# A change to a kernel

A Trainium2 kernel in raw Bass. Each change is traced through the code before it is run; then its result is given, and at the end why.

## The inputs

From the reference program:

~~~python
D_MODEL = 1024
BATCH = 1
SEQ = 256
DEPTH = 2
ATT_HEADS = 8
ATT_HEAD_DIM = 64
ATT_WIDTH = ATT_HEADS * ATT_HEAD_DIM
DILATED_PATTERNS = ((128, 1), (512, 4), (2048, 16))
ATT_BLOCK = 128
ROPE_THETA = 500000.0
ROPE_DIM = ATT_HEAD_DIM // 4
MLSTM_HEADS = 4
MLSTM_HEAD_DIM = 128
MLSTM_WIDTH = MLSTM_HEADS * MLSTM_HEAD_DIM
MLSTM_CHUNK = 64
CONV_WIDTH = 4
FORGET_BIAS = 3.0
D_FF = 4 * D_MODEL
NORM_EPS = 1e-6
COL_AQ = 0
COL_AK = COL_AQ + ATT_WIDTH
COL_AV = COL_AK + ATT_WIDTH
COL_MQ = COL_AV + ATT_WIDTH
COL_MK = COL_MQ + MLSTM_WIDTH
COL_MV = COL_MK + MLSTM_WIDTH
COL_MO = COL_MV + MLSTM_WIDTH
COL_MI = COL_MO + MLSTM_WIDTH
COL_MF = COL_MI + MLSTM_HEADS
COL_GA = COL_MF + MLSTM_HEADS
COL_GB = COL_GA + D_MODEL
D_IN = COL_GB + D_MODEL
N_BRANCH = 4
BRANCH_W = 256
GM_GROUPS = 4
GM_CHUNK = 128
GM_GD = BRANCH_W // GM_GROUPS
POOL_WINDOWS = (2, 4, 8, 16)
POOL_GD = BRANCH_W // len(POOL_WINDOWS)
ATT_HEADS_2 = 4
ATT_HD = BRANCH_W // ATT_HEADS_2
IDX_HD = 32
def setup_inputs(seed=0):
    out = dict(first_inputs(seed))
    for name, value in second_inputs(seed + 1).items():
        if name != "x":
            out[name + "_2"] = value
    return out
def setup_inputs(seed=0):
    import zlib
    import numpy as np
    out = dict(_drawn_inputs(seed))
    spreads = {}
    factors = {'gm_v_g_2': 3.214, 'conv_ln_b_2': 4.981, 'conv_b_2': 3.331, 'conv_ln_g_2': 2.841}
    for name, (base, spread) in spreads.items():
        noise = np.random.default_rng([zlib.crc32(name.encode()), seed]).standard_normal(out[name].shape)
        drawn = base * np.exp(spread * noise) if base else spread * noise
        out[name] = __import__('jax').numpy.asarray(drawn.astype(out[name].dtype))
    for name, factor in factors.items():
        out[name] = (out[name] * factor).astype(out[name].dtype)
    return out
~~~

## The kernel

This version passes the check below. Parts that the changes do not touch are left out, as marked.

~~~python
import math
from contextlib import ExitStack
import numpy as np
import concourse.bass as bass
from concourse import mybir
from concourse.alu_op_type import AluOpType as ALU
F32, F32R, I32 = mybir.dt.float32, mybir.dt.float32r, mybir.dt.int32
ACT = mybir.ActivationFunctionType
AX = mybir.AxisListType
P = 128
SEQ, DM, DEPTH = 256, 1024, 2
TT = SEQ // P
# ... lines 13 to 28 left out
FF_B = 11
# ... lines 30 to 33 left out
KB_ID, KB_ADD, KB_CNT, KB_TRI, KB_ONE, KB_END = np.cumsum([0, P, 3 * P, 2 * SEQ, P, P])
# ... lines 35 to 38 left out
CARRIED.update(xT_done="qkT_done", uv_done="yaT_done", hT_done="hnT_done", rbc_done="nm_done", up0_done="s_done",
               xH_ready="qkF_ready", x_ready="ya_split", nH_ready="yaH_ready", n_ready="yb_split")
class Signal:
    def __init__(self, sem, per, start=0):
        self.sem, self.per, self.start = sem, per, start
    def at(self, layer, n):
        return layer * self.per + (self.start + n)
# ... lines 46 to 49 left out
        self.sem, self.per, self.n = sem, per, 0
# ... lines 51 to 53 left out
    def at(self, layer, later=0):
        return layer * self.per + (self.n - later)
class Stream:
# ... lines 57 to 59 left out
    def count(self, layer, c, trips=0):
        return (layer * (self.per // SLOTS) + trips) * SLOTS + (self.base + c + 1)
    def results(self, layer, c, trips=0):
        return self.count(layer, c, trips) + SLOTS
# ... lines 64 to 85 left out
        ins = dve.scalar_tensor_tensor(y, t, -1.5, y, ALU.add, ALU.mult)
# ... lines 87 to 91 left out
def split_high(k, act, st, layer, c, trips=0):
    s = c % SLOTS
    act.wait_ge(k.raw_loaded[s], st.loads(layer, c, trips))
    act.wait_ge(k.chunk_done, st.count(layer, c, trips))
    act.activation(k.w_hi[:, s, :], k.raw[:, s, :], ACT.Copy).then_inc(k.hi_ready, 1)
def split_low(k, dve, st, layer, c, trips=0):
    s = c % SLOTS
    dve.wait_ge(k.hi_ready, st.count(layer, c, trips))
# ... lines 100 to 107 left out
    def upto(self, c):
        while self.next <= c:
            self.split(*self.args, self.next)
            self.next += 1
# ... lines 112 to 115 left out
def f_chunk(k, pe, c, banks, rows, act, pairs_ready=None, tiles=2):
# ... lines 117 to 119 left out
    for bank, kts in zip(banks, rows):
        for n in range(tiles):
            out = k.ps[:, bank, n * SEQ:(n + 1) * SEQ]
            for i, kt in enumerate(kts):
# ... lines 124 to 126 left out
                end = product(pe, out, (hi[:, kt, cols], lo[:, kt, cols]), act(kt), i == 0, i == len(kts) - 1)
    end.then_inc(k.chunk_done, 1)
def f_pair(k, pe, c, bank, ready=None):
# ... lines 130 to 132 left out
    for n in range(2):
        both = k.ps[:, bank + n, :].rearrange("p (a n) -> p a n", a=2)
        high = k.ps[:, bank + n, 0:SEQ]
        cols = slice(n * P, (n + 1) * P)
        for kt in range(KT):
# ... lines 138 to 146 left out
def halves(k, bank):
    return k.ps[:, bank:bank + 2, :].rearrange("p b (a n) -> p b n a", a=2)
def t_last(k, pe, chunks, out, part_done=None):
    for tt in range(TT):
        for n, (c, act) in enumerate(chunks):
# ... lines 152 to 165 left out
def t_chunk(k, pe, c, kts, cols, act, out, first, end, tile_done=None, between=None, part_done=None, enter=None):
    s = c % SLOTS
    w = CH // len(kts)
    hi = k.w_hi[:, s, :].rearrange("p (k n) -> p k n", k=len(kts))
    lo = k.w_lo[:, s, :].rearrange("p (k n) -> p k n", k=len(kts))
    step = min(cols, 512)
    for tt in range(TT):
        for h in range(max(1, cols // 512)):
            for i, kt in enumerate(kts):
# ... lines 175 to 178 left out
                ins = product(pe, out(tt, h), a, b, first and i == 0, end and i == len(kts) - 1)
# ... lines 180 to 191 left out
def split_high_half(k, act, st, layer, c, h):
    s = c % SLOTS
    cols = slice(h * CH // 2, (h + 1) * CH // 2)
    if h == 0:
        act.wait_ge(k.raw_loaded[s], st.loads(layer, c))
        act.wait_ge(k.chunk_done, st.count(layer, c))
    ins = act.activation(k.w_hi[:, s, cols], k.raw[:, s, cols], ACT.Copy)
    if h == 0:
        ins.then_inc(k.half_high, 1)
    else:
        ins.then_inc(k.hi_ready, 1)
def split_low_half(k, dve, st, layer, c, h, n):
    s = c % SLOTS
    cols = slice(h * CH // 2, (h + 1) * CH // 2)
    if h == 0:
        dve.wait_ge(k.half_high, n)
    else:
        dve.wait_ge(k.hi_ready, st.count(layer, c))
    ins = dve.tensor_tensor(k.w_lo[:, s, cols], k.raw[:, s, cols], k.w_hi[:, s, cols].bitcast(F32), ALU.subtract)
    if h == 1:
        ins.then_inc(k.lo_ready, 1)
def residual(k, dve, st, layer, c, n, scale, between=None):
    for tt in range(TT):
# ... lines 215 to 236 left out
def raw_transpose(k, pe, layer, n, stage):
    for b in range(4):
        if b % 2 == 0:
            pe.wait_ge(k.x_new.sem, k.x_new.at(layer, 4 * n + 3 + b // 2))
        for kk in range(2):
            for tt in range(TT):
                kt = 2 * b + kk
                ins = pe.transpose(k.ps[:, 4 + b, kk * SEQ + tt * P:kk * SEQ + (tt + 1) * P],
                                   k.x[:, tt, kt * P:(kt + 1) * P], k.ident)
        ins.then_inc(k.nT_done.sem, 1)
def scaled_transpose(k, pe, layer, stage):
    for b in range(4):
# ... lines 249 to 252 left out
        for kk in range(2):
            for tt in range(TT):
                kt = 2 * b + kk
                ins = pe.transpose(k.ps[:, 4 + b, kk * SEQ + tt * P:kk * SEQ + (tt + 1) * P],
                                   k.xs[:, tt, kt * P:(kt + 1) * P], k.ident)
# ... lines 258 to 277 left out
def first_block(nc, k, d, sems, block):
    with ExitStack() as ctx:
        def sb(name, shape, dt=F32):
            return ctx.enter_context(nc.sbuf_tensor(name, shape, dt))
        def sig(name, per, start=0):
            k.signals[name] = Signal(sems.enter_context(nc.semaphore("a_" + name)), per, start)
            return k.signals[name]
        st = Stream(0, CA)
        consts = k.consts
        k.ident = consts[:, KA_ID:KA_FREQ]
# ... lines 288 to 421 left out
        def _(act):
# ... lines 423 to 427 left out
            for l in range(DEPTH):
# ... lines 429 to 484 left out
                def gate_in(i, ahead=True):
                    c = 13 + i
                    act.wait_ge(k.chunk_done, st.results(l, c))
                    for n in range(2):
                        f = 2 * i + n
                        out = mo[:, f, :] if i < 2 else gates[:, f - 4, :]
                        ins = act.activation(out, k.ps[:, i % 2, n * SEQ:(n + 1) * SEQ], ACT.Tanh,
                                             bias=par[:, PA_BMO + f:PA_BMO + f + 1], scale=0.5)
                    ins.then_inc(f_evicted.sem, 1)
                    if ahead:
                        high.upto(c + 3)
                high.upto(15)
                gate_in(0)
                gate_in(1)
# ... lines 499 to 506 left out
                gate_in(2)
                soft(1)
                gate_in(3)
# ... lines 510 to 514 left out
                gate_in(4)
                def weights_T(i):
                    act.wait_ge(pT_done.sem, pT_done.at(l, i + 1))
                    for n, b in enumerate(((4, 5), (6, 7), (4, 5))[i]):
# ... lines 519 to 528 left out
                gate_in(5)
                weights_T(1)
                gate_in(6)
                weights_T(2)
                gate_in(7)
                act.wait_ge(yb_ready.sem, yb_ready.at(l, 1))
                act.activation(yH[:, 4:8, :].rearrange("p f n -> p (f n)"), hn[:, :], ACT.Copy).then_inc(ybH_ready.sem, 1)
                gate_in(8, False)
# ... lines 537 to 541 left out
                gate_in(9)
# ... lines 543 to 569 left out
        def _(dve):
# ... lines 571 to 605 left out
            for l in range(DEPTH):
# ... lines 607 to 612 left out
                if l == 0:
                    dve.wait_ge(k.hi_ready, st.count(0, 0))
# ... lines 615 to 629 left out
                for n in range(4):
# ... lines 631 to 648 left out
                    if n == 1:
# ... lines 650 to 652 left out
                        for tt in range(TT):
                            q1, q2 = qk_tok[:, tt, :, 0:RH], qk_tok[:, tt, :, RH:2 * RH]
                            cs, sn = mid(cos[:, tt, :], 2 * AH), mid(sin[:, tt, :], 2 * AH)
                            for i, (a, b) in enumerate(((q1, cs), (q2, sn), (q2, cs), (q1, sn))):
# ... lines 657 to 714 left out
                def masked(qt):
                    dve.wait_ge(sc_done.sem, sc_done.at(l, 2 - qt))
                    n = (qt + 1) * P
                    lo, banks = (0, slice(2, 4)) if qt == 0 else (P, slice(4, 8))
                    src = k.ps[:, banks, :].rearrange("p b (h n) -> p (b h) n", n=n)
# ... lines 720 to 861 left out
        def _(pe):
# ... lines 863 to 865 left out
            for l in range(DEPTH):
# ... lines 867 to 872 left out
                for n in range(4):
                    for half in range(2):
                        c = 2 * n + half
                        def enter(pair):
                            if (l, c, pair) == (0, 0, 0):
                                pe.wait_ge(half0_low.sem, 1)
                            else:
                                pe.wait_ge(k.lo_ready, st.count(l, c))
                            pe.wait_ge(k.a_ready.sem, k.a_ready.at(l, 2 * c + pair + 1))
                        if n >= 2:
                            pe.wait_ge(k.lo_ready, st.count(l, c))
# ... lines 884 to 892 left out
                for b in range(4):
                    for n in range(2):
                        for tt in range(TT):
                            f = 2 * b + n
                            ins = pe.transpose(k.ps[:, 4 + b, n * SEQ + tt * P:n * SEQ + (tt + 1) * P], qk_tok[:, tt, 2 * f:2 * f + 2, :].rearrange("p h d -> p (h d)"), k.ident)
                    ins.then_inc(qkT_done.sem, 1)
                def feature(i, c):
                    pe.wait_ge(k.lo_ready, st.count(l, c))
# ... lines 901 to 907 left out
                pe.wait_ge(k.lo_ready, st.count(l, 12))
# ... lines 909 to 931 left out
                for i, row in enumerate((1, 3)):
                    for tt in range(TT):
                        ins = pe.transpose(k.ps[:, 6, (2 * i + tt) * MH:(2 * i + tt + 1) * MH], g_rows[:, row, tt * P:(tt + 1) * P], k.ident[0:MH, 0:MH])
# ... lines 935 to 954 left out
                def weights_T(i):
                    for n, b in enumerate(((4, 5), (6, 7), (4, 5))[i]):
                        for s in range(4):
# ... lines 958 to 962 left out
                            ins = pe.transpose(k.ps[:, b, s * P:(s + 1) * P], src, k.ident)
# ... lines 964 to 969 left out
                for h in range(MH):
                    for tt in range(TT):
                        ins = pe.transpose(k.ps[:, 2 + h // 2, (h % 2) * SEQ + tt * P:(h % 2) * SEQ + (tt + 1) * P], hn_v[:, tt * MH + h, :], k.ident)
# ... lines 973 to 988 left out
                for f in range(4):
                    for tt in range(TT):
                        ins = pe.transpose(k.ps[:, 4 + f // 2, (f % 2) * SEQ + tt * P:(f % 2) * SEQ + (tt + 1) * P], ya[:, tt * 512 + f * P:tt * 512 + (f + 1) * P], k.ident)
                ins.then_inc(yaT_done.sem, 1)
                feature(13, 22)
                for i in range(4):
                    c = 23 + i
                    pe.wait_ge(k.lo_ready, st.count(l, c))
# ... lines 997 to 1006 left out
                for i in range(4):
                    c = 27 + i
                    pe.wait_ge(k.lo_ready, st.count(l, c))
# ... lines 1010 to 1014 left out
                def up(j, c, trips=0, q=0):
                    pe.wait_ge(k.lo_ready, st.count(l, c, trips))
# ... lines 1017 to 1019 left out
                def down(j, c, trips=0, q=0):
                    pe.wait_ge(k.lo_ready, st.count(l, c, trips))
# ... lines 1022 to 1045 left out
def second_block(nc, k, d, sems, block):
    with ExitStack() as ctx:
        def sb(name, shape, dt=F32):
            return ctx.enter_context(nc.sbuf_tensor(name, shape, dt))
        def sig(name, per, start=0):
            if name in CARRIED:
                s = k.signals[CARRIED[name]]
                return Signal(s.sem, per, s.at(DEPTH, 0) + start)
            return Signal(sems.enter_context(nc.semaphore("b_" + name)), per, start)
        st = Stream(DEPTH * CA, CB)
        consts = k.consts
        k.ident = consts[:, KB_ID:KB_ADD]
# ... lines 1058 to 1101 left out
        conv_p = sum4[:, :, 0:SEQ]
        weighed = [pooled[:, :, :], sum2[:, :, 0:SEQ]]
        cstat = sb("cstat", [P, 4, TT])
        vstat = sb("vstat", [P, 4, TT])
        pss = sb("pss", [P, 4, TT])
        neg_half, e_mix = sb("neg_half", [P, TT]), sb("e_mix", [P, TT])
        stat = sb("stat", [P, 7, TT])
        rho, var, e_mlp, ss = (stat[:, i, :] for i in range(4))
        first_v, first_r, first_s = (stat[:, i, :] for i in (4, 5, 6))
        yH, yL = k.aH, k.aL
        hidH = k.mixH[:, 0:2 * 512].rearrange("p (s n) -> p s n", s=2)
        hidL = k.mixL[:, 0:2 * 512].rearrange("p (s n) -> p s n", s=2)
        flat = lambda v: v.rearrange("p f n -> p (f n)")
        const_loaded, par_loaded = Signal(k.consts_b_loaded, 16), Signal(k.par_b_loaded, 32)
# ... lines 1116 to 1122 stand in the diff
            sig("pss_ready", 12), sig("xs_ready", 12), sig("pvar_ready", 6), sig("root_ready", 6))
        first_ss, first_xf, first_var, first_root, first_x, gain_ready = (
            sig(n, 0) for n in ("first_ss", "first_xf", "first_var", "first_root", "first_x", "gain_ready"))
        gated0_ready = sig("gated0_ready", 2)
        up0_done, silu0_ready, hT_done, diag_ready, rbc_done, rbc_ready = (
            sig("up0_done", 4), sig("silu0_ready", 2), sig("hT_done", 2), sig("diag_ready", 2), sig("rbc_done", 2), sig("rbc_ready", 2))
        asum_ready, bsum_ready = (sig(n, 2 * (FF_B - 1)) for n in ("asum_ready", "bsum_ready"))
        hid_b = GU[:, 2 * 512:3 * 512]
        scaled_ready, uv_done = sig("scaled_ready", 2 * (FF_B - 1)), sig("uv_done", 1)
        xs = gates[:, 16:24, :].rearrange("p (t a) n -> p t (a n)", t=TT)
        junk = [RL[:, 0:DM], qkF[:, :, :].rearrange("p f n -> p (f n)")]
        r_rows = keep[:, 0:SEQ]
        nH = k.mixH[:, :].rearrange("p (f n) -> p f n", f=8)
        nL = k.mixL[:, :].rearrange("p (f n) -> p f n", f=8)
# ... lines 1137 to 1156 left out
        pmm_done, y1H_ready, y1_split = (sig(n, 1) for n in ("pmm_done", "y1H_ready", "y1_split"))
        mix_ready, mixH_ready, mix_split = (sig(n, 4) for n in ("mix_ready", "mixH_ready", "mix_split"))
        branch_ready = sig("branch_ready", 4 * NBR)
        dve_chain, pool_chain, pool_pre = sig("dve_chain", DVE_B), sig("pool_chain", POOL_B), sig("pool_pre", 0)
        F0 = (0, CB - 3 * FF_B)
        M0 = 3 * FF_B
        G0 = M0 + 9
        BR = M0 + 25
        WO = BR + 4
        def a_chunk(f, j):
            return F0[f] + (3 * j - 1 if j else 0)
        def b_chunk(f, j):
            return F0[f] + (3 * j if j else 1)
# ... lines 1170 to 1179 stand in the diff
            elif n == 0:
                eng.wait_ge(x_new.sem, x_new.at(l - 1, 8 + 2 * tt + h + 1))
            else:
                eng.wait_ge(x_new.sem, x_new.at(l, 4 * (n - 1) + 2 * tt + h + 1))
        def norm_gain(n):
            lo = (PB_N1, PB_NM, PB_N2)[n]
            return par[:, lo:lo + 8]
        def post_last(n):
            return (M0 - 1, F0[1] - 1, CB - 1)[n]
        @block.gpsimd
        def _(pool):
            pool.wait_ge(k.a_ready.sem, k.a_ready.at(DEPTH - 1, 12))
            pool.dma_start(v_gain[:, :], d.v_gain[0].partition_broadcast(P)).then_inc(par_loaded.sem, 16)
# ... lines 1193 to 1220 left out
            for l in range(DEPTH):
# ... lines 1222 to 1281 left out
                pool.tensor_tensor(pooled[0:64, 1, :], sum8[0:64, 0, POOL_PAD:], inv_count[0:64, 1, :], ALU.mult).then_inc(ch.sem, ch.one())
                pool.wait_ge(ch.sem, ch.at(l))
                pool.tensor_tensor(pooled[64:P, 1, :], sum2[64:P, 1, POOL_PAD:], inv_count[64:P, 1, :], ALU.mult).then_inc(ch.sem, ch.one())
                pool.wait_ge(ch.sem, ch.at(l))
                pool.tensor_tensor(pooled[:, :, :], pooled[:, :, :], pz[:, :, POOL_PAD:], ALU.subtract).then_inc(pool_ready.sem, 1)
                for i in range(4):
                    g = gated[i % 2]
                    for n in (0, 2):
                        pool.wait_ge(branch_ready.sem, branch_ready.at(l, NBR * i + n + 2))
                        pool.tensor_tensor(g[n], g[n], g[n + 1], ALU.add).then_inc(ch.sem, ch.one())
                    pool.wait_ge(ch.sem, ch.at(l))
                    pool.tensor_tensor(g[0], g[0], g[2], ALU.add).then_inc(mix_ready.sem, 1)
                post_root(l, 1)
                norm_root(l, 2)
# ... lines 1296 to 1302 stand in the diff
                if l + 1 < DEPTH:
                    pool.wait_ge(x_new.sem, x_new.at(l, 12))
                    pool.dma_start(gain_row[:, :], d.post_gains[l * 3 + 3].partition_broadcast(P)).then_inc(row_loaded.sem, 16)
                assert ch.n == POOL_B, ("pool", ch.n)
        @block.sync
        def _(sp):
            with sp.Fori(1, DEPTH * CB // SLOTS) as g:
                for s in range(SLOTS):
                    sp.wait_ge(k.lo_ready, g * SLOTS + (DEPTH * CA + s - SLOTS + 1))
                    sp.dma_start(k.raw[:, s, :], d.w_b[g * SLOTS + s]).then_inc(k.raw_loaded[s], 16)
            for tt in range(TT):
                for h in range(2):
                    cols = slice(h * DM // 2, (h + 1) * DM // 2)
                    sp.wait_ge(x_new.sem, x_new.at(DEPTH - 1, 8 + 2 * tt + h + 1))
                    sp.dma_start(d.out[tt * P:(tt + 1) * P, cols], k.x[:, tt, cols]).then_inc(k.stored, 16)
            sp.wait_ge(k.stored, 16 * 2 * TT)
        @block.scalar
# ... lines 1320 to 1326 stand in the diff
                                             ACT.Copy, scale=gain[:, kt:kt + 1])
                    ins.then_inc(xH_ready.sem, 1)
            def x_square(l, n, tt):
                wait_x(act, l, n, tt, 1)
                done, out = (first_ss, first_s) if (l, n) == (0, 0) else (ss_ready, ss)
                act.activation(junk[tt], k.x[:, tt, :], ACT.Square, accum_out=out[:, tt:tt + 1]).then_inc(done.sem, 1)
            def post_square(l, n, tt, h):
                if (tt, h) == (1, 1):
                    act.wait_ge(k.chunk_done, st.results(l, post_last(n)))
                else:
                    act.wait_ge(part_done.sem, part_done.at(l, 3 * n + 2 * tt + h + 1))
                act.activation(junk[tt][:, h * 512:(h + 1) * 512], k.ps[:, 4 + 2 * tt + h, :], ACT.Square,
                               accum_out=pss[:, h, tt:tt + 1]).then_inc(pss_ready.sem, 1)
            def mlp(l, f, after):
                base = (l * 2 + f) * FF_B
                first = F0[f]
                for tt in range(TT):
                    if tt == 1:
                        act.wait_ge(k.chunk_done, st.results(l, a_chunk(f, 0)))
                    else:
                        act.wait_ge(up0_done.sem, up0_done.at(l, 2 * f + 1))
# ... lines 1348 to 1370 left out
                    act.activation(hidH[:, j % 2, :], hid_r[:, j % 2, :], ACT.Copy).then_inc(hidH_ready.sem, 1)
                    for c in highs[2:]:
                        split_high(k, act, st, l, c, trips)
                with act.Fori(0, 4) as q:
                    for j in (1, 2):
                        unit(j, [first + 3 * j + i for i in (2, 3, 4)], q * 2, q * 2)
                unit(9, [first + 3 * 9 + i for i in (2, 3, 4)])
                last_unit(10)
            def turn_in(l, n, lc, c):
                nl, nn = (l, n + 1) if n < 2 else (l + 1, 0)
                post_square(l, n, 0, 0)
                post_square(l, n, 0, 1)
                split_high_half(k, act, st, lc, c + 1, 0)
                post_square(l, n, 1, 0)
# ... lines 1385 to 1392 stand in the diff
                x_square(l, n, 0)
                x_high(l, n, 1)
                x_square(l, n, 1)
            act.wait_ge(gain_ready.sem, 1)
            for l in range(DEPTH):
                high = Splitter(split_high, k, act, st, l, AHEAD_HIGH)
                act.wait_ge(par_loaded.sem, par_loaded.at(l, 32))
                norm_in(l, 0)
                if l == 0:
                    for tt in range(TT):
                        act.wait_ge(first_xf.sem, tt + 1)
                        act.activation(junk[tt], k.x[:, tt, :], ACT.Square, accum_out=ss[:, tt:tt + 1]).then_inc(ss_ready.sem, 1)
                high.upto(F0[0] + 2)
                act.activation(wi_hi, wi, ACT.Copy).then_inc(wi_high.sem, 1)
# ... lines 1407 to 1419 left out
                for tt in range(TT):
                    if tt == 0:
                        act.wait_ge(uv_done.sem, uv_done.at(l, 1))
# ... lines 1423 to 1464 left out
                        for h in range(IH):
                            ins = act.activation(rel[:, h, :], k.ps[:, 4 + h, 0:3 * P], ACT.Relu, scale=ID ** -0.5)
                        ins.then_inc(rel_ready.sem, 1)
                    high.upto(M0 + 10 + i)
                def gate_in(i):
                    act.wait_ge(k.chunk_done, st.results(l, G0 + i))
                    act.activation(flat(gates[:, 2 * i:2 * i + 2, :]), k.ps[:, (i + 1) % 2, :], ACT.Tanh, scale=0.5)\
                       .then_inc(f_evicted.sem, 1)
                    high.upto(G0 + i + 3)
                def soft(qt):
                    act.wait_ge(max_ready.sem, max_ready.at(l, 2 - qt))
                    n, lo = (P, 0) if qt == 0 else (2 * P, P)
                    for h in range(BH):
# ... lines 1478 to 1487 stand in the diff
                    ins = act.activation(pT[:, 2 * n:2 * n + 2, 1:3, :],
                                         k.ps[:, 2 + n, :].rearrange("p (h b n) -> p h b n", h=2, b=2), ACT.Copy)
                ins.then_inc(pT_ready.sem, 1)
                act.wait_ge(pT_done.sem, pT_done.at(l, 2))
                act.activation(pT[:, :, 0, :], k.ps[:, 4, :].rearrange("p (h n) -> p h n", h=BH), ACT.Copy)\
                   .then_inc(pT_ready.sem, 1)
                gate_in(8)
                gate_in(9)
                act.wait_ge(y2T_done.sem, y2T_done.at(l, 1))
                act.activation(flat(yH[:, 4:6, :]), k.ps[:, 3, :], ACT.Copy).then_inc(y2H_ready.sem, 1)
                gate_in(10)
                act.wait_ge(xc_ready.sem, xc_ready.at(l, 1))
                for tt in range(TT):
                    act.activation(conv_y[:, tt, :], xc[:, tt, :], ACT.Square, accum_out=cstat[:, 1, tt:tt + 1])\
                       .then_inc(css_ready.sem, 1)
                gate_in(11)
                gate_in(12)
# ... lines 1505 to 1511 left out
                gate_in(13)
# ... lines 1513 to 1521 left out
                gate_in(14)
                gate_in(15)
                for i in range(4):
                    high.upto(min(BR + 3 + i, F0[1] - 1))
# ... lines 1526 to 1529 left out
                turn_in(l, 1, l, F0[1])
                high.next = F0[1] + 2
                norm_in(l, 2)
                high.upto(F0[1] + 2)
                mlp(l, 1, (l + 1, 0) if l + 1 < DEPTH else None)
                if l + 1 < DEPTH:
                    turn_in(l, 2, l + 1, 0)
                else:
                    for tt in range(TT):
                        for h in range(2):
                            post_square(l, 2, tt, h)
        @block.vector
        def _(dve):
            dve.wait_ge(const_loaded.sem, 16)
# ... lines 1544 to 1550 stand in the diff
                                                       gain[:, kt:kt + 1], k.aH[:, kt, tt * P:(tt + 1) * P].bitcast(F32),
                                                       ALU.mult, ALU.subtract)
                    ins.then_inc(x_ready.sem, 1)
            def post_gain(l, n, tt, h):
                if (tt, h) == (0, 0):
                    dve.wait_ge(row_loaded.sem, row_loaded.at(l, 16 * (n + 1)))
                dve.wait_ge(pss_ready.sem, pss_ready.at(l, 4 * n + 2 * tt + h + 1))
                cols = slice(h * DM // 2, (h + 1) * DM // 2)
                dve.scalar_tensor_tensor(xs[:, tt, cols], k.ps[:, 4 + 2 * tt + h, :], DM ** 0.5 * (1.0 if n == 1 else 0.5),
                                         gain_row[:, cols], ALU.mult, ALU.mult).then_inc(xs_ready.sem, 1)
            def post_var(l, n, tt):
                dve.wait_ge(pss_ready.sem, pss_ready.at(l, 4 * n + 2 * tt + 2))
                e = e_mix if n == 1 else e_mlp
                if n != 1:
# ... lines 1565 to 1581 left out
                else:
                    dve.tensor_scalar(var, ss, 1.0 / DM, EPS, ALU.mult, ALU.add).then_inc(var_ready.sem, 1)
                if n != 1:
                    dve.wait_ge(var_ready.sem, var_ready.at(l, n + 1))
                    dve.tensor_scalar(e_mlp, var, DM * EPS, None, ALU.mult).then_inc(e_ready.sem, 1)
            def turn(l, n, lc, c, ch):
                split_low(k, dve, st, lc, c)
                post_gain(l, n, 0, 0)
                post_var(l, n, 0)
                post_gain(l, n, 0, 1)
                post_add(l, n, 0, 0)
                post_add(l, n, 0, 1)
                split_low_half(k, dve, st, lc, c + 1, 0, 3 * l + n + 1)
                nl, nn = (l, n + 1) if n < 2 else (l + 1, 0)
# ... lines 1596 to 1607 stand in the diff
                dve.wait_ge(rstd_ready.sem, rstd_ready.at(l, 2 * f + 1))
                for tt in range(TT):
                    ins = dve.tensor_scalar(diag[:, tt, :], k.ident, rho[:, tt:tt + 1], None, ALU.mult)
                ins.then_inc(diag_ready.sem, 1)
                for tt in range(TT):
                    if tt == 0:
                        dve.wait_ge(silu0_ready.sem, silu0_ready.at(l, f + 1))
                        dve.wait_ge(up0_done.sem, up0_done.at(l, 2 * f + 2))
                    else:
                        dve.wait_ge(silu_ready.sem, base + 1)
                        dve.wait_ge(k.chunk_done, st.results(l, b_chunk(f, 0)))
                    r = hid_r[:, 0, tt * BW:(tt + 1) * BW]
                    dve.tensor_tensor(r, r, k.ps[:, 2 * tt + 1, 0:BW], ALU.mult)\
                       .then_inc(gated0_ready.sem if tt == 0 else gated_ready.sem, 1)
# ... lines 1622 to 1659 left out
            for l in range(DEPTH):
# ... lines 1661 to 1837 left out
                for tt in range(TT):
                    ins = dve.tensor_scalar(diag[:, tt, :], k.ident, cstat[:, 2, tt:tt + 1], None, ALU.mult)
# ... lines 1840 to 1849 left out
                                         ALU.mult, ALU.subtract).then_inc(y3_split.sem, 1)
                dve.wait_ge(y1H_ready.sem, y1H_ready.at(l, 1))
                for g in range(4):
                    j, e = g // 2, g % 2
                    half = slice(e * 64, (e + 1) * 64)
                    ins = dve.scalar_tensor_tensor(yL[half, 2 + j, :], k.ps[half, 4 + 2 * e, j * SEQ:(j + 1) * SEQ],
                                                   par[half, PB_PS + j:PB_PS + j + 1], yH[half, 2 + j, :].bitcast(F32),
                                                   ALU.mult, ALU.subtract)
                ins.then_inc(y1_split.sem, 1)
                low.upto(BR + 1)
                dve.wait_ge(f_evicted.sem, f_evicted.at(l, 22))
                def mix_low(i):
                    dve.wait_ge(mixH_ready.sem, mixH_ready.at(l, i + 1))
                    dve.scalar_tensor_tensor(flat(nL[:, 2 * i:2 * i + 2, :]), gated[i % 2][0], 0.5,
# ... lines 1864 to 1870 stand in the diff
                    for n in range(NBR):
                        g = flat(gates[:, 8 * n + 2 * i:8 * n + 2 * i + 2, :])
                        dve.scalar_tensor_tensor(gated[i % 2][n], g, 1.0, k.ps[:, 4 * ((i + 1) % 2) + n, :], ALU.add, ALU.mult)\
# ... lines 1874 to 1880 stand in the diff
                low.next = F0[1] + 2
                norm_var(l, 2, ch)
                low.upto(F0[1] + 2)
                mlp(l, low, 1)
                if l + 1 < DEPTH:
                    turn(l, 2, l + 1, 0, ch)
                else:
                    for tt in range(TT):
                        post_gain(l, 2, tt, 0)
                        post_var(l, 2, tt)
                        post_gain(l, 2, tt, 1)
                        post_add(l, 2, tt, 0)
                        post_add(l, 2, tt, 1)
                assert ch.n == DVE_B - (l > 0), ("dve", ch.n)
        @block.tensor
        def _(pe):
            aop = lambda kt: (k.aH[:, kt, :], k.aL[:, kt, :])
# ... lines 1898 to 1915 stand in the diff
                    hi = k.w_hi[:, s, :].rearrange("p (k n) -> p k n", k=2)
                    lo = k.w_lo[:, s, :].rearrange("p (k n) -> p k n", k=2)
                    cols = slice(h * 512, (h + 1) * 512)
                    for i in range(2):
                        a = [x[:, tt * P:(tt + 1) * P] for x in act(i)]
                        ins = product(pe, t_out(tt, h), a, (hi[:, i, cols], lo[:, i, cols]), False, end and i == 1)
                    return ins
                part(c0, act0, 0, 0, False)
                part(c0, act0, 0, 1, False)
                part(c0, act0, 1, 0, False)
                wait1()
                part(c1, act1, 0, 0, True).then_inc(part_done.sem, 1)
                part(c1, act1, 0, 1, True).then_inc(part_done.sem, 1)
# ... lines 1929 to 1932 left out
                part(c1, act1, 1, 1, True).then_inc(k.chunk_done, 1)
            def mlp(l, f):
                n = 2 * f
                base0 = (l * 2 + f) * FF_B
                def up_first(c, bank, tt, kts):
                    s = c % SLOTS
                    hi = k.w_hi[:, s, :].rearrange("p (k n) -> p k n", k=8)
                    lo = k.w_lo[:, s, :].rearrange("p (k n) -> p k n", k=8)
                    for kt in kts:
                        wait_part(l, n, tt, kt)
                        a = [v[:, kt, tt * P:(tt + 1) * P] for v in (k.aH, k.aL)]
                        ins = product(pe, k.ps[:, bank, 0:BW], a, (hi[:, kt, :], lo[:, kt, :]), kt == 0, kt == KT - 1)
                    return ins
# ... lines 1946 to 1959 stand in the diff
                    base = (l * 2 + f) * FF_B + q
                    pe.wait_ge(k.lo_ready, st.count(l, a_chunk(f, j), trips))
                    if j >= 2:
                        pe.wait_ge(asum_ready.sem, (l * 2 + f) * (FF_B - 1) + q + (j - 1))
                    else:
                        pe.wait_ge(gated0_ready.sem, gated0_ready.at(l, f + 1))
                    f_pair(k, pe, a_chunk(f, j), 0)
                    if j == 1:
                        pe.wait_ge(gated_ready.sem, base + 1)
                        pe.wait_ge(diag_ready.sem, diag_ready.at(l, f + 1))
                        for tt in range(TT):
                            ins = pe.matmul(k.ps[:, 5, tt * P:(tt + 1) * P], ones, diag[:, tt, :], start=True, stop=True)
                        ins.then_inc(rbc_done.sem, 1)
                        for kt in range(2):
                            for tt in range(TT):
                                ins = pe.transpose(k.ps[:, 4, kt * SEQ + tt * P:kt * SEQ + (tt + 1) * P],
                                                   hid_r[:, 0, tt * BW + kt * P:tt * BW + (kt + 1) * P], k.ident)
                        ins.then_inc(hT_done.sem, 1)
                    pe.wait_ge(k.lo_ready, st.count(l, b_chunk(f, j), trips))
# ... lines 1979 to 1983 left out
                def down(j, trips=0, q=0):
                    pe.wait_ge(k.lo_ready, st.count(l, down_chunk(f, j), trips))
                    pe.wait_ge(hid_ready.sem, (l * 2 + f) * FF_B + q + (j + 1))
                    t_chunk(k, pe, down_chunk(f, j), range(2), DM, hid(j), t_out, j == 0, False)
                def wait_last():
                    pe.wait_ge(k.lo_ready, st.count(l, down_chunk(f, 10)))
# ... lines 1990 to 1998 left out
                pe.wait_ge(k.lo_ready, st.count(l, down_chunk(f, 9)))
                pe.wait_ge(hid_ready.sem, (l * 2 + f) * FF_B + 10)
                if f == 0:
                    turn = lambda: x_transpose(l, 1, 0)
                elif l + 1 < DEPTH:
                    turn = lambda: x_transpose(l + 1, 0, 0)
                else:
                    turn = None
                t_pair(down_chunk(f, 9), down_chunk(f, 10), hid(9), hid(10), wait_last, turn)
            for l in range(DEPTH):
                mlp(l, 0)
                def uv_part(half, tt, kts):
                    s = (M0 + half) % SLOTS
                    hi = k.w_hi[:, s, :].rearrange("p (k n) -> p k n", k=4)
                    lo = k.w_lo[:, s, :].rearrange("p (k n) -> p k n", k=4)
                    for i in kts:
                        kt = 4 * half + i
                        wait_part(l, 1, tt, kt)
                        a = [v[:, kt, tt * P:(tt + 1) * P] for v in (k.aH, k.aL)]
                        ins = product(pe, k.ps[:, 2 + tt, :], a, (hi[:, i, :], lo[:, i, :]), kt == 0, kt == KT - 1)
                    return ins
# ... lines 2020 to 2028 stand in the diff
                    if b % 2 == 0:
                        pe.wait_ge(scaled0.sem, scaled0.at(l, b // 2 + 1))
                        pe.wait_ge(scaled1.sem, scaled1.at(l, b // 2 + 1))
                    for kk in range(2):
                        for tt in range(TT):
                            kt = 2 * b + kk
                            ins = pe.transpose(k.ps[:, 4 + b, kk * SEQ + tt * P:kk * SEQ + (tt + 1) * P],
                                               xs[:, tt, kt * P:(kt + 1) * P], k.ident)
                    ins.then_inc(nT_done.sem, 1)
                pe.wait_ge(k.lo_ready, st.count(l, M0 + 2))
                t_chunk(k, pe, M0 + 2, range(8), 256, aop, lambda tt, h: k.ps[:, 0, tt * BW:(tt + 1) * BW], True, True)
                pe.wait_ge(n_ready.sem, n_ready.at(l, 4))
                pe.wait_ge(par_loaded.sem, par_loaded.at(l, 32))
# ... lines 2042 to 2046 left out
                def feature(i):
                    pe.wait_ge(k.lo_ready, st.count(l, M0 + i))
# ... lines 2049 to 2057 left out
                for tt in range(TT):
                    out, a = k.ps[:, 6, SEQ + tt * IH:SEQ + (tt + 1) * IH], wi_rows[:, tt * P:(tt + 1) * P]
                    pe.matmul(out, a, k.ident[0:2 * IH, 0:IH], start=True, stop=False)
                    ins = pe.matmul(out, a, k.ident[0:2 * IH, IH:2 * IH], start=False, stop=True)
# ... lines 2062 to 2071 left out
                def to_features(bank, src, by=None):
                    for f in range(2):
                        for tt in range(TT):
                            out, a = k.ps[:, bank, f * SEQ + tt * P:f * SEQ + (tt + 1) * P], src[:, tt, f * P:(f + 1) * P]
                            if by is None:
                                ins = pe.transpose(out, a, k.ident)
# ... lines 2078 to 2110 left out
                for h in range(BH):
                    for kb in range(2):
                        ins = pe.transpose(k.ps[:, 2 + h // 2, (h % 2) * SEQ + kb * P:(h % 2) * SEQ + (kb + 1) * P], logit[:, h, (1 + kb) * P:(2 + kb) * P], k.ident)
                ins.then_inc(pT_done.sem, 1)
                for h in range(BH):
                    ins = pe.transpose(k.ps[:, 4, h * P:(h + 1) * P], logit[:, h, 0:P], k.ident)
# ... lines 2117 to 2131 left out
                for tt in range(TT):
                    for f in range(2):
                        ins = pe.transpose(k.ps[:, 6, tt * BW + f * P:tt * BW + (f + 1) * P], conv_y[:, f, tt * P:(tt + 1) * P], k.ident)
# ... lines 2135 to 2151 left out
                for i in range(4):
                    pe.wait_ge(k.lo_ready, st.count(l, BR + i))
# ... lines 2154 to 2162 left out
                    f_chunk(k, pe, BR + i, [4 * ((i + 1) % 2) + n for n in range(NBR)], [(2 * n, 2 * n + 1) for n in range(NBR)], yop)
                pe.wait_ge(branch_ready.sem, branch_ready.at(l, NBR * 3))
                def wait_mixed(i):
                    pe.wait_ge(k.lo_ready, st.count(l, WO + i))
# ... lines 2167 to 2171 left out
                t_pair(WO + 2, WO + 3, lambda i: nop(4 + i), lambda i: nop(6 + i), lambda: wait_mixed(3),
                       lambda: x_transpose(l, 2, 0))
# ... lines 2174 to 2180 left out
    k.ps = ctx.enter_context(nc.psum_tensor("ps", [P, 8, 512], F32))
# ... lines 2182 to 2245 left out
def constants_b():
# ... lines 2247 to 2251 left out
    count = c[:, KB_CNT:KB_TRI].reshape(P, 2, SEQ)
    for g, w in enumerate((2, 4, 8, 16)):
        count[64 * (g % 2):64 * (g % 2) + 64, g // 2] = 1.0 / np.minimum(np.arange(1, SEQ + 1), w)
    c[:, KB_CNT:KB_TRI] = count.reshape(P, -1)
# ... lines 2256 to 2334 left out
~~~

## The check

Each version is built for the chip and then run in the instruction-level simulator with its race detector on. The run must end, and the outputs must be finite and agree with the reference within bounds. A version can fail by a data race, a semaphore race, a deadlock, NaN or inf, wrong values, a read of memory that it has not written, or a refusal by the build. The simulator fills memory that was never written with NaN and refuses most reads of bytes that still belong to an earlier tile.

## Change 1, to the kernel above

~~~diff
--- before.py
+++ after.py
@@ -1116,7 +1116,7 @@
         row_loaded, bias_moved = sig("row_loaded", 48), Signal(k.bias_moved, 0)
         x_new, part_done = sig("x_new", 12), sig("part_done", 9)
         ss_ready, var_ready, rstd_ready, e_ready = sig("ss_ready", 6), sig("var_ready", 3), sig("rstd_ready", 3), sig("e_ready", 2)
-        xT_done, xH_ready, x_ready = sig("xT_done", 18), sig("xH_ready", 18), sig("x_ready", 18)
+        xT_done, xH_ready, x_ready = sig("xT_done", 24), sig("xH_ready", 24), sig("x_ready", 24)
         scaled0, scaled1 = sig("scaled0", 2), sig("scaled1", 2)
         nT_done, nH_ready, n_ready = sig("nT_done", 4), sig("nH_ready", 4), sig("n_ready", 4)
         pss_ready, xs_ready, pvar_ready, root_ready = (
@@ -1170,10 +1170,8 @@
         def down_chunk(f, j):
             return F0[f] + (3 * j + 4 if j < FF_B - 1 else 3 * FF_B - 1)
         def x_parts(n, tt):
-            if tt == 1:
-                return [(6 * n + 4 + h + 1, h, range(4 * h, 4 * h + 4), k.ps[:, 6 + h, :]) for h in range(2)]
-            banks = (4, 0, 5, 1) if n == 1 else (4, 2, 5, 3)
-            return [(6 * n + i + 1, i // 2, range(2 * i, 2 * i + 2), k.ps[:, banks[i], :]) for i in range(4)]
+            banks = (6, 4, 7, 5) if tt else (4, 0, 5, 1) if n == 1 else (4, 2, 5, 3)
+            return [(8 * n + 4 * tt + i + 1, range(2 * i, 2 * i + 2), k.ps[:, banks[i], :]) for i in range(4)]
         def wait_x(eng, l, n, tt, h):
             if n == 0 and l == 0:
                 eng.wait_ge(k.first_x.sem, k.first_x.at(DEPTH, 2 * tt + h + 1))
@@ -1296,7 +1294,7 @@
                 pool.wait_ge(x_new.sem, x_new.at(l, 8))
                 pool.dma_start(gain_row[:, :], d.post_gains[l * 3 + 2].partition_broadcast(P)).then_inc(row_loaded.sem, 16)
                 if l + 1 < DEPTH:
-                    pool.wait_ge(x_ready.sem, x_ready.at(l, 18))
+                    pool.wait_ge(x_ready.sem, x_ready.at(l, 24))
                     pool.dma_start(par[:, :], d.par_b[(l + 1) * P:(l + 2) * P, :]).then_inc(par_loaded.sem, 16)
                     pool.dma_start(v_gain[:, :], d.v_gain[l + 1].partition_broadcast(P)).then_inc(par_loaded.sem, 16)
                 post_root(l, 2)
@@ -1320,7 +1318,7 @@
         def _(act):
             def x_high(l, n, tt):
                 gain = norm_gain(n)
-                for count, h, kts, bank in x_parts(n, tt):
+                for count, kts, bank in x_parts(n, tt):
                     act.wait_ge(xT_done.sem, xT_done.at(l, count))
                     for j, kt in enumerate(kts):
                         ins = act.activation(k.aH[:, kt, tt * P:(tt + 1) * P], bank[:, j * P:(j + 1) * P],
@@ -1385,8 +1383,8 @@
                 if nn == 0:
                     act.wait_ge(par_loaded.sem, par_loaded.at(nl, 32))
                 x_high(nl, nn, 0)
+                split_high_half(k, act, st, lc, c + 1, 1)
                 post_square(l, n, 1, 1)
-                split_high_half(k, act, st, lc, c + 1, 1)
             def norm_in(l, n):
                 if (l, n) == (0, 0):
                     x_high(l, n, 0)
@@ -1478,10 +1476,11 @@
                         ins = act.activation(logit[:, h, lo:lo + n], logit[:, h, lo:lo + n], ACT.Exp,
                                              bias=rmax[:, qt, h:h + 1])
                     ins.then_inc(exp_ready.sem, 1)
-                for i in range(7):
+                for i in range(6):
                     gate_in(i)
                 soft(1)
                 soft(0)
+                gate_in(6)
                 gate_in(7)
                 act.wait_ge(pT_done.sem, pT_done.at(l, 1))
                 for n in range(2):
@@ -1544,7 +1543,7 @@
             dve.memset(v_tok[:, :, :, BD:BD + 1], 1.0).then_inc(vone_ready.sem, 1)
             def x_low(l, n, tt):
                 gain = norm_gain(n)
-                for count, h, kts, bank in x_parts(n, tt):
+                for count, kts, bank in x_parts(n, tt):
                     dve.wait_ge(xH_ready.sem, xH_ready.at(l, count))
                     for j, kt in enumerate(kts):
                         ins = dve.scalar_tensor_tensor(k.aL[:, kt, tt * P:(tt + 1) * P], bank[:, j * P:(j + 1) * P],
@@ -1596,12 +1595,12 @@
                 if nn == 0:
                     dve.wait_ge(par_loaded.sem, par_loaded.at(nl, 32))
                 x_low(nl, nn, 0)
+                split_low_half(k, dve, st, lc, c + 1, 1, 3 * l + n + 1)
                 post_var(l, n, 1)
                 post_gain(l, n, 1, 0)
                 post_gain(l, n, 1, 1)
                 post_add(l, n, 1, 0)
                 post_add(l, n, 1, 1)
-                split_low_half(k, dve, st, lc, c + 1, 1, 3 * l + n + 1)
                 x_low(nl, nn, 1)
             def mlp(l, low, f):
                 base = (l * 2 + f) * FF_B
@@ -1864,7 +1863,7 @@
                                              flat(nH[:, 2 * i:2 * i + 2, :]).bitcast(F32), ALU.mult, ALU.subtract)\
                        .then_inc(mix_split.sem, 1)
                 for i in range(4):
-                    low.upto(BR + (1, 3, 4, 5)[i])
+                    low.upto(BR + 2 + i)
                     dve.wait_ge(k.chunk_done, st.results(l, BR + i))
                     if i >= 2:
                         dve.wait_ge(mix_split.sem, mix_split.at(l, i - 1))
@@ -1874,7 +1873,7 @@
                            .then_inc(branch_ready.sem, 1)
                     if i:
                         mix_low(i - 1)
-                low.upto(BR + 5)
+                low.upto(BR + 6)
                 mix_low(3)
                 low.upto(F0[1] - 1)
                 turn(l, 1, l, F0[1], ch)
@@ -1898,18 +1897,16 @@
             yop = lambda kt: (yH[:, kt, :], yL[:, kt, :])
             nop = lambda kt: (nH[:, kt, :], nL[:, kt, :])
             t_out = lambda tt, h: k.ps[:, 4 + 2 * tt + h, :]
-            def x_transpose(l, n, tt):
-                for i, (count, h, kts, bank) in enumerate(x_parts(n, tt)):
-                    if tt == 1 or i % 2 == 0:
-                        wait_x(pe, l, n, tt, h)
-                    for j, kt in enumerate(kts):
-                        ins = pe.transpose(bank[:, j * P:(j + 1) * P], k.x[:, tt, kt * P:(kt + 1) * P], k.ident)
-                    ins.then_inc(xT_done.sem, 1)
+            def x_transpose(l, n, tt, parts=range(2)):
+                for h in parts:
+                    wait_x(pe, l, n, tt, h)
+                    for count, kts, bank in x_parts(n, tt)[2 * h:2 * h + 2]:
+                        for j, kt in enumerate(kts):
+                            ins = pe.transpose(bank[:, j * P:(j + 1) * P], k.x[:, tt, kt * P:(kt + 1) * P], k.ident)
+                        ins.then_inc(xT_done.sem, 1)
             def wait_part(l, n, tt, kt):
-                if tt == 0 and kt % 2 == 0:
-                    pe.wait_ge(x_ready.sem, x_ready.at(l, 6 * n + kt // 2 + 1))
-                if tt == 1 and kt % 4 == 0:
-                    pe.wait_ge(x_ready.sem, x_ready.at(l, 6 * n + 4 + kt // 4 + 1))
+                if kt % 2 == 0:
+                    pe.wait_ge(x_ready.sem, x_ready.at(l, 8 * n + 4 * tt + kt // 2 + 1))
             def t_pair(c0, c1, act0, act1, wait1, between):
                 def part(c, act, tt, h, end):
                     s = c % SLOTS
@@ -1946,14 +1943,13 @@
                 ca, cb = a_chunk(f, 0), b_chunk(f, 0)
                 if (l, n) == (0, 0):
                     x_transpose(l, n, 0)
-                    x_transpose(l, n, 1)
                 pe.wait_ge(k.lo_ready, st.count(l, ca))
                 up_first(ca, 0, 0, range(8)).then_inc(up0_done.sem, 1)
                 pe.wait_ge(k.lo_ready, st.count(l, cb))
-                up_first(cb, 1, 0, range(4))
-                if (l, n) != (0, 0):
-                    x_transpose(l, n, 1)
-                up_first(cb, 1, 0, range(4, 8)).then_inc(up0_done.sem, 1)
+                up_first(cb, 1, 0, range(6))
+                x_transpose(l, n, 1, range(1))
+                up_first(cb, 1, 0, range(6, 8)).then_inc(up0_done.sem, 1)
+                x_transpose(l, n, 1, range(1, 2))
                 up_first(ca, 2, 1, range(8)).then_inc(k.chunk_done, 1)
                 up_first(cb, 3, 1, range(8)).then_inc(k.chunk_done, 1)
                 def up(j, trips=0, q=0):
@@ -2020,9 +2016,10 @@
                 pe.wait_ge(k.lo_ready, st.count(l, M0))
                 uv_part(0, 0, range(4))
                 pe.wait_ge(k.lo_ready, st.count(l, M0 + 1))
-                uv_part(1, 0, range(2))
-                x_transpose(l, 1, 1)
-                uv_part(1, 0, range(2, 4)).then_inc(uv_done.sem, 1)
+                uv_part(1, 0, range(3))
+                x_transpose(l, 1, 1, range(1))
+                uv_part(1, 0, range(3, 4)).then_inc(uv_done.sem, 1)
+                x_transpose(l, 1, 1, range(1, 2))
                 uv_part(0, 1, range(4)).then_inc(k.chunk_done, 1)
                 uv_part(1, 1, range(4)).then_inc(k.chunk_done, 1)
                 for b in range(4):
~~~

### Trace

**Step 1, hunks.**
1. xT_done, xH_ready, x_ready: 18 to 24 per layer.
2. `x_parts`: tt=1 becomes four parts of two transposes in banks 6, 4, 7, 5; count 8n+4tt+i+1.
3. Pool: wait for `x_ready.at(l, 24)` before par and v_gain are reloaded.
4. `x_high` unpacks three values.
5. ACT `turn_in`: second half of w_hi for c+1 goes before `post_square(l, n, 1, 1)`.
6. ACT: `gate_in(6)` goes behind soft(1), soft(0).
7. `x_low` unpacks three values.
8. DVE `turn`: the w_lo half goes before post_var(1).
9. DVE branch loop: low.upto(BR+2+i).
10. After the loop: BR+6 for BR+5.
11. `x_transpose` takes `parts`; `wait_part` gets new counts.
12. mlp: tt=1 transposes split around cb's last two kts, for (0,0) too.
13. uv: the same split, at kt 7.

**Step 2, counts.** For n=0 the tt=0 parts give 1..4 and the tt=1 parts 5..8. For n=1 they give 9..16, and for n=2 17..24. PE increments xT_done once per part; ACT and DVE once per part. Program order on PE is tt=0, then h=0 (parts 0,1), then h=1 (parts 2,3), matching the count order. `wait_part` asks 8n+4tt+kt//2+1: kt=6, tt=1, n=2 gives 16+4+4=24, the last one. The pool's 24 is therefore the final x_low of the layer, after the last read of gains. `x_parts(n, tt)[2 * h:2 * h + 2]` yields two entries with three fields each, as every printed loop unpacks. The carried starts come from `s.at(DEPTH, 0)` of block one and do not depend on 24. No printed user keeps the old 6n or 18.

**Step 3, does the tt=1 transpose into bank 4 overwrite tt=0 data still being read?** Bank 4 held tt=0 part 0 (kt 0,1), bank 5 part 2 (kt 4,5). For mlp, `up_first(cb, 1, 0, range(6))` comes first, and already `up_first(ca, 0, 0, range(8))` waited for x_ready 8n+1..8n+4. x_ready follows xH_ready, so both ACT and DVE have left banks 4 and 5. For uv, `uv_part(0, 0, range(4))` waits 9 and 10, `uv_part(1, 0, range(3))` covers kt 4,5,6 and waits 11 and 12. Again all four are consumed. Banks 6 and 7 are residual outputs: h=0 waits x_new of (1,0), whose post_add follows post_gain(1,0) and post_gain(1,1) on DVE; the squares precede through pss_ready. Bank 7 waits for (1,1). Both overwrites are ordered.

**Step 4, does some engine share a bank with PE during this?** While PE writes 6 then 4, ACT may still read 7 only in post_square(1,1), already finished because post_gain(1,1) waited on pss_ready. While PE writes 7 then 5, ACT and DVE read 6 and 4. After bank 6 is complete its readers start and PE is in bank 4, a different bank. The Trainium skill's PSUM page makes two engines collide per bank and quadrant; none coincide here. cb's group in bank 1 is interrupted by transposes elsewhere, and a first_mm clears only its own bank, so kt 6 and 7 still add. In uv the group is in bank 2, likewise safe.

**Step 5, are banks 4 and 5 free afterwards?** nT_done transposes write 4..7 after `uv_part(1, 1, range(4))`, which has waited 13..16. In mlp, j=1 writes banks 4 and 5 after both tt=1 up_first calls waited through 8n+8. Free in both.

**Step 6, startup at (0,0): deadlock?** ACT runs x_high(0), x_square(0), x_high(1), and x_high(1) now needs PE to pass lo_ready of chunks 0 and 1. `high.upto(F0[0] + 2)` comes only after norm_in. If chunks 0 and 1 were split there, this would hang. But the Splitter begins at AHEAD_HIGH for every layer, and for layer 1 chunk 1 is split by turn_in's halves, with chunk 0 handled through mlp's `after`; the parallel `high.next = F0[1] + 2` fits a start of 2. Block two's printed ACT prologue splits nothing before the loop and its loads start at group 1, so block one prepares chunks 0 and 1. The value, and DVE's order at l=0, are in lines left out. The in-place rewrite of k.x, if one follows first_ss, still comes after x_high(tt), which waited for all four parts of that tt.

**Step 7, moved halves in turn.** DVE's second half waits `hi_ready` for c+1. ACT raises it after x_high(0), which needs tt=0 transposes, which need x_new of tt=0; DVE posts those before x_low(0). No edge leads back. The slot's chunk_done and raw_loaded were waited at h==0 on ACT, so w_hi and w_lo are free. lo_ready order stays c, then c+1. ACT's post_square(1,1) then needs PE's last part, which needs c1 of the old stream and comes after the tt=0 transposes. The new half does not hold PE.

**Step 8, low.upto(BR+2) at i=0.** With G0=M0+9 and BR=M0+25, gate_in(15) is followed by high.upto(G0+18)=BR+2. That needs no branch result from DVE, since the slot's earlier chunk is at or before BR-1 for SLOTS of three or more. DVE has also passed f_evicted 22. At i=1,2,3 the values 3,4,5 equal the old. After the loop, BR+6 needs ACT's i=3 split, which is `min(BR+3+3, F0[1]-1)`. That is reached after the mixH of i=2, which depends on branch 2 already evicted. mix_low(2) was done inside i=3. So mix_low(3) is only delayed.

**Step 9, gate_in(6) after soft.** Before soft, ACT has now split only to G0+8, not G0+9, and has evicted gates 0..5. PE may run through G0+7, since G0+8 needs bank (8+1)%2=1, held by gate 6. A hang needs PE to issue the scores after G0+8, or DVE to demand lo of G0+9 before max_ready. Both orders are in left-out lines. soft touches logit and rmax, gate_in touches gates, so data do not conflict. The pT evictions still follow gate_in(7), and gate 8 follows them. This stays the least supported spot; printed lines show no cycle.

**Step 10, aH and aL.** Operands keep their shapes: bank[:, j*P:(j+1)*P] with j 0,1 stays inside 256 columns, both halves written by that part's two transposes before the increment. All reads find written bytes.

**Step 11, weighing.** No fault was established. The riskiest new access is the tt=1 transpose into bank 4, closed by `pe.wait_ge(x_ready.sem, x_ready.at(l, 8 * n + 4 * tt + kt // 2 + 1))` met for tt=0 earlier in PE's order. The remaining risk is a deadlock at the moved gate_in(6) or at startup. The forecast is that the version passes.

Verdict before the run: it passes the check (chance of passing: 79 in 100).

### Result

The version passed the check.

## Why change 1 passed

A near version failed with a data race:

~~~text
PsumBankConflict: PSUM bank conflict (core 0): PE WRITE(ps) and the earlier Activation READ(ps) both use PSUM bank 4, partitions 0-31, and nothing orders them: the earlier instruction is Activation instruction #381 and engine PE is only synchronized with Activation instructions through #379.
Prior Instruction I-6969 : ACT Activation out=[dt.float32r@a_set+256:[[4096, 128], [1, 128]]] in=[dt.float32@ps_set+2176:[[4096, 128], [1, 128]], 0, dt.float32@rows_set+1279:[[2056, 128], [1, 1]], 0] func=ActivationFunctionType.Copy  update:S[a_qkF_ready]++1
[cut]
~~~

From that version to this one:

~~~diff
--- before.py
+++ after.py
@@ -1944,14 +1944,11 @@
                 if (l, n) == (0, 0):
                     x_transpose(l, n, 0)
-                    x_transpose(l, n, 1)
                 pe.wait_ge(k.lo_ready, st.count(l, ca))
                 up_first(ca, 0, 0, range(8)).then_inc(up0_done.sem, 1)
                 pe.wait_ge(k.lo_ready, st.count(l, cb))
                 up_first(cb, 1, 0, range(6))
-                if (l, n) != (0, 0):
-                    x_transpose(l, n, 1, range(1))
+                x_transpose(l, n, 1, range(1))
                 up_first(cb, 1, 0, range(6, 8)).then_inc(up0_done.sem, 1)
-                if (l, n) != (0, 0):
-                    x_transpose(l, n, 1, range(1, 2))
+                x_transpose(l, n, 1, range(1, 2))
                 up_first(ca, 2, 1, range(8)).then_inc(k.chunk_done, 1)
                 up_first(cb, 3, 1, range(8)).then_inc(k.chunk_done, 1)
~~~

The easiest place to break is the second token tile's transpose into PSUM bank 4. `banks = (6, 4, 7, 5) if tt` sends its second part there, where `(4, 2, 5, 3)` or `(4, 0, 5, 1)` put part 0 of tile 0. ACT and DVE read bank 4 to fill aH and aL.

In this version `up_first(ca, 0, 0, range(8))` runs before the tile 1 transposes in every mlp. Its `wait_part` calls pass x_ready 8n+1 to 8n+4, which DVE raises after ACT's xH_ready, so both readers have left banks 4 and 5. In the uv path `uv_part(0, 0, range(4))` and `uv_part(1, 0, range(3))` wait for 9 to 12.

The near version called `x_transpose(l, n, 1)` straight after `x_transpose(l, n, 0)` at (0, 0), with only `wait_x` between. The message's ACT read at ps_set+2176 is 4·512+128: bank 4, j = 1. Its output a_set+256 is likely kt 1 of tile 0, and a_qkF_ready is the carried xH_ready. The PE write is not named; it is likely part 1 of tile 1. PE was synchronized only through ACT #379, and the read is #381.

The rule, from the message and the Trainium skill's PSUM page: two engines on one bank and quadrant need an order between them.

The trace in hindsight. The forecast was right. Step 3 decided it: it asked about bank 4 and closed it with the x_ready waits before the tile 1 transposes. It did not single out (0, 0), where the near version failed, though its mlp argument covers that case. Step 6 rested on the left-out value of AHEAD_HIGH and on unseen DVE order, step 8 on the unseen body of ACT's branch loop, and step 9 on the unseen PE and DVE order around the scores. The pass settles in the simulator that neither startup nor the moved `gate_in(6)` deadlocks. It settles nothing about the chip.

To carry over. When a transpose's output moves to a PSUM bank that an earlier tile used, check on every path, the first iteration's special case included, that PE has waited for both readers of that bank before the write.
